# A change to a kernel

A Trainium2 kernel in Tile for eight cores. Each change is traced through the code before it is run; then its result is given, and at the end why.

## The inputs

From the reference program:

~~~python
D_MODEL = 1024
BATCH = 1
SEQ = 512
DEPTH = 2
GRID_W = 64
CTX_LEN = 256
MIX_W = D_MODEL
N_MIXERS = 4
GROUP_W = MIX_W // N_MIXERS
HEAD_DIM = 64
A_HEADS = GROUP_W // HEAD_DIM
A_KV_HEADS = A_HEADS // 2
A_WINDOW = 128
A_BLOCK = 128
B_CHUNK = 128
B_GROUPS = 4
B_GROUP_W = GROUP_W // B_GROUPS
C_POOLS = (2, 4, 8, 16)
C_GROUP_W = GROUP_W // len(C_POOLS)
D_HEADS = GROUP_W // HEAD_DIM
D_WIN_ROWS = 8
D_WIN_COLS = 16
FF_DIM = ((8 * D_MODEL + 3 * 256 - 1) // (3 * 256)) * 256
ROPE_BASE = 10000.0
NORM_EPS = 1e-6
NEG_INF = -1e30
IN_WIDTHS = (A_HEADS * HEAD_DIM, A_KV_HEADS * HEAD_DIM, A_KV_HEADS * HEAD_DIM,
             GROUP_W, GROUP_W,
             GROUP_W,
             D_HEADS * HEAD_DIM, D_HEADS * HEAD_DIM, D_HEADS * HEAD_DIM)
IN_TOTAL = sum(IN_WIDTHS)
kernel_name = "hymba_style_hybrid_dit_block"
_drawn_inputs = setup_float32
def setup_float32(seed: int = 0) -> dict:
    key = jax.random.key(0)
    ks = jax.random.split(key, 24)
    f32 = jnp.float32
    def nrm(k, shape, s):
        return jax.random.normal(k, shape, f32) * s
    D, L = D_MODEL, DEPTH
    return {
        "x": nrm(ks[0], (BATCH, SEQ, D), 1.0),
        "c": nrm(ks[1], (BATCH, D), 1.0),
        "ctx": nrm(ks[2], (BATCH, CTX_LEN, D), 1.0),
        "c_ctx": nrm(ks[3], (D,), 1.0),
        "w_mod": nrm(ks[4], (L, D, 6 * D), 0.5 * D ** -0.5),
        "b_mod": nrm(ks[5], (L, 6 * D), 0.02),
        "g_mix": 1.0 + nrm(ks[6], (L, D), 0.05),
        "g_ffn": 1.0 + nrm(ks[7], (L, D), 0.05),
        "w_in": nrm(ks[8], (L, D, IN_TOTAL), D ** -0.5),
        "w_out": nrm(ks[9], (L, MIX_W, D), MIX_W ** -0.5),
        "a_q_gain": 1.0 + nrm(ks[10], (L, HEAD_DIM), 0.05),
        "a_k_gain": 1.0 + nrm(ks[11], (L, HEAD_DIM), 0.05),
        "a_sink": nrm(ks[12], (L, A_HEADS), 0.5),
        "b_v_gain": 1.0 + nrm(ks[13], (L, GROUP_W), 0.05),
        "b_w_s": nrm(ks[14], (L, B_GROUPS, B_CHUNK, B_CHUNK), B_CHUNK ** -0.5),
        "b_b_s": 1.0 + nrm(ks[15], (L, B_GROUPS, B_CHUNK), 0.02),
        "c_w_pool": nrm(ks[16], (L, len(C_POOLS), C_GROUP_W, C_GROUP_W), C_GROUP_W ** -0.5),
        "c_scale": 1.0 + nrm(ks[17], (L, GROUP_W), 0.1),
        "d_q_gain": 1.0 + nrm(ks[18], (L, HEAD_DIM), 0.05),
        "d_k_gain": 1.0 + nrm(ks[19], (L, HEAD_DIM), 0.05),
        "d_rpb": nrm(ks[20], (L, D_HEADS, 2 * D_WIN_ROWS - 1, 2 * D_WIN_COLS - 1), 0.1),
        "w_gate": nrm(ks[21], (L, D, FF_DIM), D ** -0.5),
        "w_up": nrm(ks[22], (L, D, FF_DIM), D ** -0.5),
        "w_down": nrm(ks[23], (L, FF_DIM, D), FF_DIM ** -0.5),
    }
def setup_float32(seed=0):
    import zlib
    import numpy as np
    out = dict(_drawn_inputs(seed))
    spreads = {}
    factors = {'ctx': 2.943,
     'g_mix': 3.296,
     'g_ffn': 2.693,
     'a_q_gain': 8.0,
     'a_k_gain': 8.0,
     'a_sink': 8.0,
     'b_v_gain': 7.296,
     'b_b_s': 8.0,
     'c_scale': 3.061,
     'd_q_gain': 8.0,
     'd_k_gain': 8.0,
     'd_rpb': 39.765}
    for name, (base, spread) in spreads.items():
        noise = np.random.default_rng([zlib.crc32(name.encode()), seed]).standard_normal(out[name].shape)
        drawn = base * np.exp(spread * noise) if base else spread * noise
        out[name] = __import__('jax').numpy.asarray(drawn.astype(out[name].dtype))
    for name, factor in factors.items():
        out[name] = (out[name] * factor).astype(out[name].dtype)
    return out
def setup_inputs():
    return {k: jnp.asarray(v).astype(jnp.bfloat16) for k, v in setup_float32(0).items()}
~~~

## The kernel

This version passes the check below. Parts that the changes do not touch are left out, as marked.

~~~python
import numpy as np
import concourse.bass as bass
from concourse import mybir
BF = mybir.dt.bfloat16
F32 = mybir.dt.float32
AF = mybir.ActivationFunctionType
OP = mybir.AluOpType
AXL = mybir.AxisListType
AX = ("core_a", "core_b", "hbm")
GRP = [list(range(8))]
NEG = -1e30
def input_shard_spec():
    return {
        "x": (None, AX, None),
        "ctx": (None, AX, None),
        "c": (None, AX),
        "c_ctx": (AX,),
        "w_mod": (None, AX, None),
        "w_gate": (None, None, AX),
        "w_up": (None, None, AX),
        "w_down": (None, AX, None),
    }
def _bf(a):
    import ml_dtypes
    return np.ascontiguousarray(a.astype(ml_dtypes.bfloat16))
# ... lines 26 to 54 left out
    add = np.zeros((2, 128, 896))
    add[0] = np.where(np.abs(j[None, :] - 384 - p[:, None]) <= 128, 0.0, NEG)
    cq = p % 64
    ck = j % 64
    st = np.clip(cq - 8, 0, 48)
    ok = (ck[None, :] >= st[:, None]) & (ck[None, :] < st[:, None] + 16)
    mul[1] = ok
    add[1] = np.where(ok, 0.0, NEG)
# ... lines 63 to 75 left out
    pc = np.zeros((8, 128, 8), np.float32)
# ... lines 77 to 85 left out
def kernel(tc, ins, outs):
    nc = tc.nc
    T = {k: nc.inline_tensor(v, name="tab_" + k) for k, v in _tables().items()}
    from contextlib import ExitStack
    with ExitStack() as es:
        W = es.enter_context(tc.sbuf_pool(name="W", bufs=1))
        A = es.enter_context(tc.sbuf_pool(name="A", bufs=1))
        A2 = es.enter_context(tc.sbuf_pool(name="A2", bufs=2))
        PB = es.enter_context(tc.psum_pool(name="PB", bufs=2))
        PP = es.enter_context(tc.psum_pool(name="PP", bufs=2))
        PC = es.enter_context(tc.psum_pool(name="PC", bufs=2))
        dram = es.enter_context(tc.tile_pool(name="dram", bufs=1, space=bass.MemoryType.DRAM))
        def big():
            return PB.tile([128, 1024], F32, name="S")
        def sp(dt=F32):
            return PP.tile([128, 512 if dt == F32 else 1024], dt, name="pt")
        def sc(dt=F32):
            return PC.tile([128, 512 if dt == F32 else 1024], dt, name="bc")
        def exch(pairs, mode, stream=None, after=()):
            with ExitStack() as st:
                for t in after:
                    st.enter_context(tc.issue_after(t.ins))
                with tc.collective(replica_groups=GRP, shared_outs=[o for o, _, _ in pairs], sems=len(pairs), stream=stream) as cc:
                    for i, (o, s, pat) in enumerate(pairs):
                        inc = cc.remote_dma_broadcast_einops(o, s, remote_sem=cc.sems[i], sizes={"j": 4} if "(j p)" in pat else None, **{mode: pat})
                    for i, (o, s, pat) in enumerate(pairs):
                        cc.wait_inc(cc.sems[i], inc, acquire=[o])
                    return cc.last_trigger
        SYNC = mybir.DependencyInfo(mybir.DependencyClass.Sync, mybir.DependencyReason.DATA)
        gate = [None]
        def ld(out, in_, eng=None):
            d = (eng or nc.sync).dma_start(out=out, in_=in_)
            if gate[0] is not None:
                tc.add_manual_dep(d.ins, gate[0].ins.name, SYNC, reason="bulk load behind the exchange")
            return d
        pidS = nc.sync.partition_id()
# ... lines 122 to 124 left out
        c2 = W.tile([128, 2], BF, name="c2")
        nc.sync.dma_start(out=c2[:, 0:1], in_=ins["c"].rearrange("o d -> d o"))
        nc.scalar.dma_start(out=c2[:, 1:2], in_=ins["c_ctx"][:].rearrange("(d o) -> d o", o=1))
        wm0 = W.tile([128, 6144], BF, name="wm0", tag="wm")
        nc.sync.dma_start(out=wm0[:, 0:2048], in_=ins["w_mod"][0, :, 0:2048])
        cst = W.tile([128, 896], BF, name="cst")
        ident, ones, oblk, flip, rot = [cst[:, i * 128:(i + 1) * 128] for i in range(5)]
        sel = cst[0:4, 640:896].rearrange("p (a b) -> p a b", a=2)
        xsh = W.tile([96, 1024], BF, name="xsh")
        nc.scalar.dma_start(out=xsh[0:64, :], in_=ins["x"][0])
        nc.scalar.dma_start(out=cst[:, 0:256], in_=T["cst"][:, 0:256])
        nc.scalar.dma_start(out=xsh[64:96, :], in_=ins["ctx"][0])
        vecr = W.tile([128, 128], BF, name="vecr")
        cs2 = W.tile([128, 2, 512], F32, name="cs2")
        cosT, sinT = cs2[:, 0, :], cs2[:, 1, :]
        pct = W.tile([128, 8], F32, name="pct")
        band = W.tile([128, 4, 96], BF, name="band")
        msk = W.tile([128, 2, 896], BF, name="msk")
        mulT, addT = msk[:, 0, :], msk[:, 1, :]
        vec2r = W.tile([16, 128], BF, name="vec2r")
        wqkv = [W.tile([128, 8, 192], BF, name=f"wqkv{l}") for l in range(2)]
        wbc = {}
        wo = {}
        wg = [W.tile([128, 8, 352], BF, name=f"wg{l}") for l in range(2)]
        wu = [W.tile([128, 8, 352], BF, name=f"wu{l}") for l in range(2)]
        wd = [W.tile([128, 3, 1024], BF, name=f"wd{l}") for l in range(2)]
        wpool = [W.tile([128, 2, 128], BF, name=f"wpool{l}") for l in range(2)]
        wsr = [W.tile([96, 4, 128], BF, name=f"wsr{l}") for l in range(2)]
        bsr = [W.tile([4, 96], BF, name=f"bsr{l}") for l in range(2)]
        rp = W.tile([15, 2, 128], BF, name="rp")
        scr = dram.tile([2 * 16 * 128], BF, name="scr")
        rT = [W.tile([128, 896], BF, name=f"rT{l}") for l in range(2)]
        skr = W.tile([128, 2, 4], BF, name="skr")
        qoff = pidS * 64 + typ * 1024
        koff = typ * (pidS * 64 + 1280) + (1 - typ) * ((pidS // 2) * 64 + 256)
        voff = typ * (pidS * 64 + 1536) + (1 - typ) * ((pidS // 2) * 64 + 384)
        qoff, koff, voff = [nc.sync.snap(nc.s_assert_within(v, 0, 1984)) for v in (qoff, koff, voff)]
        def load_qkv(l):
            wi = ins["w_in"][l].rearrange("(k p) f -> p k f", p=128)
            ld(wqkv[l][:, :, 0:64], wi[:, :, bass.ds(qoff, 64)])
            ld(wqkv[l][:, :, 64:128], wi[:, :, bass.ds(koff, 64)])
            if l:
                load_v(l)
        def load_v(l):
            ld(wqkv[l][:, :, 128:192], ins["w_in"][l].rearrange("(k p) f -> p k f", p=128)[:, :, bass.ds(voff, 64)])
        def load_uv(l):
            wbc[l] = W.tile([128, 8, 768], BF, name=f"wbc{l}", tag="wbc")
            for h in (1, 0):
                ld(wbc[l][:, :, 256 * h:256 * h + 256], ins["w_in"][l].rearrange("(k p) f -> p k f", p=128)[:, :, 512 + 256 * h:768 + 256 * h])
        def load_c(l):
            ld(wbc[l][:, :, 512:768], ins["w_in"][l].rearrange("(k p) f -> p k f", p=128)[:, :, 1024:1280])
        def load_rpb():
            nc.vector.memset(rp[:], 0.0)
            nc.gpsimd.dma_start(out=rp[:, :, 48:79], in_=ins["d_rpb"][:, bass.ds(pidG % 4, 1)].rearrange("l h a b -> (h a) l b"))
        def load_rT(l, eng):
            for r2 in range(2):
                o = l * 2048 + (1 - r2) * 128
                src = scr[o:o + 1]
                src = bass.AP(tensor=src.tensor, offset=src.offset, ap=[[1, 64], [128, 14], [1, 64]])
                ld(rT[l][r2 * 64:(r2 + 1) * 64, :].rearrange("p (m c) -> p m c", c=64), src, eng)
        def load_small(l):
            ws = ins["b_w_s"][l]
            ld(wsr[l][0:64], ws[:, bass.ds((pidS % 2) * 64, 64), :].rearrange("g p q -> p g q"))
            ld(wsr[l][64:96], ws[:, bass.ds((pidS % 4) * 32, 32), :].rearrange("g p q -> p g q"))
            ld(bsr[l][:, 0:64], ins["b_b_s"][l][:, bass.ds((pidS % 2) * 64, 64)])
            ld(bsr[l][:, 64:96], ins["b_b_s"][l][:, bass.ds((pidS % 4) * 32, 32)])
            nc.gpsimd.memset(wpool[l][:], 0.0)
            for g2 in range(2):
                ld(wpool[l][g2 * 64:(g2 + 1) * 64, :, g2 * 64:(g2 + 1) * 64],
                   ins["c_w_pool"][l].rearrange("(a b) c d -> b c a d", b=2)[g2])
        def load_out(l):
            wo[l] = W.tile([128, 8, 1024], BF, name=f"wo{l}", tag="wo")
            w = ins["w_out"][l]
            ld(wo[l][:, 4:8, :], w[256:768, :].rearrange("(k p) n -> p k n", p=128))
            for half, base in ((0, 0), (1, 768)):
                v = w[base:base + 256, :].rearrange("(R j p) n -> j R p n", R=4, j=4)
                for j in range(4):
                    ld(wo[l][half * 64:(half + 1) * 64, j, :], v[j])
        def load_gu(l):
            ld(wg[l][:], ins["w_gate"][l].rearrange("(k p) f -> p k f", p=128))
            ld(wu[l][:], ins["w_up"][l].rearrange("(k p) f -> p k f", p=128))
        def load_dn(l):
            ld(wd[l][:, 0:2, :], ins["w_down"][l][0:256].rearrange("(k p) f -> p k f", p=128))
            ld(wd[l][0:96, 2, :], ins["w_down"][l][256:352])
        nc.vector.memset(vec2r[:], 0.0)
        load_rpb()
        csr = A.tile([128, 2, 72], F32, name="csr", tag="gx")
        ld(csr[:].rearrange("p a b -> p (a b)"), T["cs"][bass.ds(typ, 1)].rearrange("o p f -> (o p) f"))
        ld(vecr[0:96, :], ins["b_mod"].rearrange("l (k p) -> (l k) p", p=128))
        ld(vecr[96:112, :], ins["g_mix"].rearrange("l (k p) -> (l k) p", p=128))
        ld(vecr[112:128, :], ins["g_ffn"].rearrange("l (k p) -> (l k) p", p=128))
        ld(vec2r[10:12, 0:64], ins["a_q_gain"][:, :])
        ld(vec2r[10:12, 64:128], ins["a_k_gain"][:, :])
        ld(vec2r[12:14, 0:64], ins["d_q_gain"][:, :])
        ld(vec2r[12:14, 64:128], ins["d_k_gain"][:, :])
        ld(vec2r[2:6, :], ins["c_scale"].rearrange("l (k p) -> (l k) p", p=128))
        ld(vec2r[6:10, :], ins["b_v_gain"].rearrange("l (k p) -> (l k) p", p=128))
        ld(cst[:, 256:896], T["cst"][:, 256:896])
        ld(pct[:], T["pc"][bass.ds(pidS, 1)].rearrange("o p f -> (o p) f"))
        sk_ap = ins["a_sink"][:, :]
        ld(skr[:], bass.AP(tensor=sk_ap.tensor, offset=sk_ap.offset, ap=[[0, 128], [4, 2], [1, 4]]))
        ENG = mybir.EngineType
        es.enter_context(tc.manual_schedule(engines={ENG.PE, ENG.Activation, ENG.DVE, ENG.SP}))
        qk = {}
        for tag, Tn in (("x", 512), ("c", 256)):
            qk[tag] = [W.tile([128, Tn], BF, name=f"{a}T{tag}") for a in "qk"]
            for t in qk[tag]:
                nc.vector.memset(t[64:128], 0.0)
        one1 = W.tile([128, 64], BF, name="one1")
        nc.vector.memset(one1[:], 1.0)
        epst = W.tile([128, 1], F32, name="epst")
        nc.vector.memset(epst[:], 1e-6)
        act = nc.scalar.activation
        V = nc.vector
        mm = nc.tensor.matmul
        def lnexp():
            return nc.scalar.preload_act_table_set("natural_log_exp_and_others")
        EPS = 1e-6
        GC = float(np.sqrt(2.0 / np.pi))
        HS = [slice(0, 4), slice(4, 8)]
        last = [None]
        def send(pairs, mode, stream=None):
            last[0] = exch(pairs, mode, stream, after=[last[0]] if last[0] is not None else ())
            return last[0]
        mod = [W.tile([128, 6, 8, 2], F32, name=f"mod{l}") for l in range(2)]
        def modulation(l, wm, s0, s1):
            return mod_send(l, mod_mm(wm, s0, s1), s0, s1)
        def mod_mm(wm, s0, s1):
            n = (s1 - s0) * 8
            ps = sp()
            for i in range(n):
                m = s0 * 8 + i
                mm(ps[:, 2 * i:2 * i + 2], wm[:, m * 128:(m + 1) * 128], cs[:], start=True, stop=True)
            return ps
        def mod_send(l, ps, s0, s1):
            n = (s1 - s0) * 8
            mp = A.tile([128, 2 * n], F32, name=f"mp{l}{s0}", tag="mp")
            V.tensor_copy(mp[:], ps[:, 0:2 * n])
            mg = A.tile([128, 8, 2 * n], F32, name=f"mg{l}{s0}", tag="mg")
            return mg, send([(mg[:], mp[:], "R p f -> S p R f")], "repeat", stream="m")
        def mod_finish(l, mg, s0, s1):
            n = (s1 - s0) * 8
            md = mod[l][:, s0:s1].rearrange("p s k v -> p (s k v)")
            V.tensor_reduce(md, mg[:].rearrange("p r f -> p f r"), AXL.X, OP.add)
            mv = mod[l][:, s0:s1].rearrange("p s k v -> p (s k) v")
            b = vec[:, l * 48 + s0 * 8:l * 48 + s1 * 8].unsqueeze(2).to_broadcast([128, n, 2])
            V.tensor_add(mv, mv, b)
            for s, gb in ((1, 96), (4, 112)):
                if s0 <= s < s1:
                    v = mod[l][:, s]
                    g = vec[:, gb + l * 8:gb + l * 8 + 8].unsqueeze(2).to_broadcast([128, 8, 2])
                    V.scalar_tensor_tensor(v, v, 1.0, g, OP.add, OP.mult)
        def bc(l, s, v, n, h):
            return mod[l][:, s, 4 * h:4 * h + 4, v].unsqueeze(2).to_broadcast([128, 4, n])
        class Norm:
            def __init__(self, l, xt, n, s_sh, s_sc, tag, pads=False, early=False):
                self.l, self.xt, self.n, self.s_sh, self.s_sc, self.tag, self.pads, self.early = l, xt, n, s_sh, s_sc, tag, pads, early
                self.v = 0 if n == 64 else 1
                self.a = A.tile([128, 8, n], F32, name=f"na{self.v}")
                self.sq = A.tile([128, 8, n], BF, name=f"sq{self.v}")
                self.r = A2.tile([128, n], F32, name=f"r{self.v}")
                self.hT = A.tile([128, 8, n], BF, name=f"hT{tag}")
            def half(self, h):
                ks = HS[h]
                act(self.sq[:, ks], self.xt[:, ks], AF.Square)
                if not self.early:
                    e = nc.gpsimd if self.v == 0 else nc.vector
                    e.tensor_tensor(self.a[:, ks], self.xt[:, ks], bc(self.l, self.s_sc, self.v, self.n, h), OP.mult)
            def sums(self):
                ps = sp()
                for k in range(8):
                    mm(ps[:, 0:self.n], ones, self.sq[:, k, :], start=k == 0, stop=k == 7)
                act(self.r[:], ps[:, 0:self.n], AF.Ln, bias=epst[:])
                act(self.r[:], self.r[:], AF.Exp, scale=-0.5)
            def rb(self):
                return self.r[:].unsqueeze(1).to_broadcast([128, 4, self.n])
            def pre(self):
                for h, ks in enumerate(HS):
                    e = nc.gpsimd if self.v == 0 and h else V
                    e.tensor_tensor(self.a[:, ks], self.xt[:, ks], self.rb(), OP.mult)
            def fin(self):
                n, v = self.n, self.v
                H = [A.tile([128, 4, 16 + 8 * n], BF, name=f"H{self.tag}{h}") for h in range(2)]
                prs = []
                for h, ks in enumerate(HS):
                    in1 = bc(self.l, self.s_sc, v, n, h) if self.early else self.rb()
                    V.tensor_tensor(self.a[:, ks], self.a[:, ks], in1, OP.mult)
                    V.tensor_tensor(self.hT[:, ks], self.a[:, ks], bc(self.l, self.s_sh, v, n, h), OP.add)
                    if self.pads:
                        nc.gpsimd.memset(H[h][:, :, 0:8], 0.0)
                        nc.gpsimd.memset(H[h][:, :, 8 + 8 * n:16 + 8 * n], 0.0)
                    prs.append((H[h][:, :, 8:8 + 8 * n], self.hT[:, ks, :], "R p k t -> S p k (R t)"))
                tr = send(prs, "repeat", stream="c" if v else None)
                return self.hT, H, tr
        vec2 = W.tile([128, 16], F32, name="vec2")
        def prep_gain(l, d):
            gq = W.tile([128, 1], F32, name=f"gq{l}")
            g2 = W.tile([128, 1], F32, name=f"g2{l}")
            V.tensor_mul(gq[:], vec2[:, 10 + l:11 + l], pct[:, 5:6])
            V.tensor_mul(g2[:], vec2[:, 12 + l:13 + l], pct[:, 6:7])
            V.tensor_add(gq[:], gq[:], g2[:])
            V.tensor_scalar_mul(gq[0:64], gq[0:64], 0.125)
            rg = W.tile([128, 128], BF, name=f"rg{l}")
            V.tensor_scalar_mul(rg[:], rot, gq[:])
            d.update(gq=gq, rg=rg)
        def prep_bias(l, d):
            TT = W.tile([128, 896], BF, name=f"TT{l}")
            e = V if l else nc.gpsimd
            e.tensor_tensor(TT[:], rT[l][:], mulT, OP.mult)
            if l:
                V.tensor_tensor(TT[:], TT[:], addT, OP.add)
            d.update(TT=TT)
        def prep_sink(l, d):
            skf = W.tile([128, 1], F32, name=f"skf{l}")
            sk = W.tile([128, 1], BF, name=f"sk{l}")
            t4 = W.tile([128, 4], F32, name=f"t4{l}")
            V.tensor_tensor(t4[:], skr[:, l, :], pct[:, 0:4], OP.mult)
            V.tensor_reduce(skf[:], t4[:], AXL.X, OP.add)
            V.tensor_add(sk[:], skf[:], pct[:, 4:5])
            d.update(sk=sk)
        def prep_bc(l, d):
            wsT = W.tile([128, 4, 96], BF, name=f"wsT{l}")
            tp = PB.tile([128, 2048], BF, name="S")
            for g in range(4):
                nc.tensor.transpose(tp[:, g * 96:(g + 1) * 96], wsr[l][:, g, :], ident[0:96, 0:96])
            nc.scalar.copy(wsT[:].rearrange("p g t -> p (g t)"), tp[:, 0:384])
            bsb = W.tile([128, 2, 96], F32, name=f"bsb{l}")
            ps = big()
            for gp in range(2):
                mm(ps[:, gp * 96:(gp + 1) * 96], sel[:, gp, :], bsr[l][:], start=True, stop=True)
            nc.scalar.copy(bsb[:].rearrange("p g t -> p (g t)"), ps[:, 0:192])
            d.update(wsT=wsT, bsb=bsb)
        class QK:
            def __init__(self, l, H, n, pr, tag):
                self.l, self.H, self.n, self.pr = l, H, n, pr
                self.ss = {}
                Tn = 8 * n
                self.ps = [big(), big()] if n == 64 else [sp()]
                self.sq = A.tile([128, Tn], BF, name=f"qsq{n}")
                self.sd = A.tile([128, Tn], F32, name=f"qsd{n}")
                self.q, self.k = qk[tag]
                if n == 64:
                    self.qn = A.tile([128, Tn], BF, name="qn")
                    self.t1 = A.tile([128, Tn], F32, name="t1")
            def p(self, i):
                return self.ps[i][:, 0:256]
            def proj(self, i, ks=range(8)):
                for k in ks:
                    mm(self.p(i), wqkv[self.l][:, k, 0:128], self.H[k // 4][:, k % 4, 8 + 256 * i:264 + 256 * i], start=k == 0, stop=k == 7)
            def square(self, i):
                c = slice(256 * i, 256 * i + 256)
                act(self.sq[:, c], self.p(i), AF.Square)
                if self.n == 64:
                    nc.scalar.copy(self.qn[:, c], self.p(i))
                    V.scalar_tensor_tensor(self.t1[:, c], self.p(i), self.pr["gq"][:], cosT[:, c], OP.mult, OP.mult)
            def sums(self, i):
                c = slice(256 * i, 256 * i + 256)
                ss = self.ss[i] = sp() if self.n == 64 else self.ps[i]
                mm(ss[:, 256:512], oblk, self.sq[:, c], start=True, stop=True)
                if self.n == 64:
                    mm(ss[:, 0:256], self.pr["rg"][:], self.qn[:, c], start=True, stop=True)
                act(self.sd[:, c], ss[:, 256:512], AF.Ln, bias=epst[:])
                act(self.sd[:, c], self.sd[:, c], AF.Exp, scale=-0.5)
            def rope(self, i):
                c = slice(256 * i, 256 * i + 256)
                t2 = A2.tile([128, 256], F32, name="t2")
                V.tensor_tensor(t2[:], self.ss[i][:, 0:256], sinT[:, c], OP.mult)
                V.tensor_tensor(self.t1[:, c], self.t1[:, c], t2[:], OP.add)
            def fin(self, i):
                c = slice(256 * i, 256 * i + 256)
                if self.n == 64:
                    V.tensor_tensor(self.k[0:64, c], self.t1[64:128, c], self.sd[64:128, c], OP.mult)
                    (nc.gpsimd if self.l else V).tensor_tensor(self.q[0:64, c], self.t1[0:64, c], self.sd[0:64, c], OP.mult)
                else:
                    gq = self.pr["gq"]
                    V.scalar_tensor_tensor(self.k[0:64, c], self.p(i)[64:128], gq[64:128], self.sd[64:128, c], OP.mult, OP.mult)
            def finq(self):
                V.scalar_tensor_tensor(self.q[0:64, :], self.p(0)[0:64], self.pr["gq"][0:64], self.sd[0:64, :], OP.mult, OP.mult)
        def v_proj(l, H, n, tag, late=False, v=None):
            nt = 8 * n // 128
            ps = sc()
            for t in range(nt):
                for k in range(8):
                    mm(ps[:, t * 64:(t + 1) * 64], H[k // 4][:, k % 4, 8 + 128 * t:136 + 128 * t],
                       wqkv[l][:, k, 128:192], start=k == 0, stop=k == 7)
            if not late:
                v = A.tile([128, nt, 64], BF, name=f"v{tag}")
            return v, lambda: V.tensor_copy(v[:].rearrange("p a b -> p (a b)"), ps[:, 0:nt * 64])
        class Att:
            def __init__(self, pr, q, kts, vts, TT, asrc, n):
                self.pr, self.q, self.kts, self.vts, self.TT, self.asrc, self.n = pr, q, kts, vts, TT, asrc, n
                self.nk = sum(w for _, w in kts)
                self.S_, self.st, self.P, self.pt, self.PT, self.D, self.rb, self.O = {}, {}, {}, {}, {}, {}, {}, {}
            def S(self, i, js=None):
                if i not in self.S_:
                    self.S_[i] = big() if self.n == 64 else sc()
                S = self.S_[i]
                o = 0
                for j, (kT, w) in enumerate(self.kts):
                    if js is None or j in js:
                        hasb = self.TT is not None and j == 0
                        if hasb:
                            b0 = 384 - 128 * i
                            mm(S[:, o:o + w], flip, self.TT[:, b0:b0 + w], start=True, stop=False)
                        mm(S[:, o:o + w], self.q[:, i * 128:(i + 1) * 128], kT[:, 0:w], start=not hasb, stop=True)
                    o += w
                if js is None or len(self.kts) - 1 in js:
                    mm(S[:, o:o + 1], ident, self.pr["sk"][:], start=True, stop=True)
            def mx(self, i):
                st = self.st[i] = A.tile([128, 4], F32, name=f"st{i}")
                V.tensor_reduce(st[:, 0:1], self.S_[i][:, 0:self.nk + 1], AXL.X, OP.max, negate=True)
            def ex(self, i):
                st, nk = self.st[i], self.nk
                P = self.P[i] = A2.tile([128, nk + 1], BF, name=f"P{self.n}")
                act(P[:], self.S_[i][:, 0:nk + 1], AF.Exp, bias=st[:, 0:1], accum_out=st[:, 1:2])
            def T(self, i):
                nkt = self.nk // 128
                pt = self.pt[i] = sp(BF) if self.n == 64 else PB.tile([128, 2048], BF, name="S")
                P = self.P[i]
                for kt in range(nkt):
                    nc.tensor.transpose(pt[:, kt * 128:(kt + 1) * 128], P[:, kt * 128:(kt + 1) * 128], ident)
                self.PT[i] = [A2.tile([128, nkt // 2, 128], BF, name=f"PT{self.n}{h}") for h in range(2)]
            def cp(self, i, h):
                if h >= 2:
                    pv = self.pt[i][:, 0:self.nk].rearrange("p (a b) -> p a b", b=128)
                    for g in range(2):
                        (V.tensor_copy if h == 2 else nc.scalar.copy)(self.PT[i][g][:], pv[:, 3 * g:3 * g + 3])
                    return
                nkt = self.nk // 128
                hs = slice(0, nkt // 2) if h == 0 else slice(nkt // 2, nkt)
                pv = self.pt[i][:, 0:self.nk].rearrange("p (a b) -> p a b", b=128)
                (nc.scalar.copy if h else V.tensor_copy)(self.PT[i][h][:], pv[:, hs])
            def dv(self, *js):
                for i in js:
                    V.reciprocal(self.st[i][:, 2:3], self.st[i][:, 1:2])
                for i in js:
                    D = self.D[i] = A2.tile([128, 128], BF, name="D")
                    V.tensor_scalar_mul(D[:], ident, self.st[i][:, 2:3])
            def pv(self, i, late=False):
                O = self.O[i] = sc() if self.n == 64 else big()
                for kt, (v, vi) in enumerate(self.vts):
                    mm(O[0:64, 0:128], v[:, vi, :], self.PT[i][2 * kt // len(self.vts)][:, kt % (len(self.vts) // 2), :], start=kt == 0, stop=kt == len(self.vts) - 1)
                mm(O[0:64, 128:256], one1[:], self.D[i][:], start=True, stop=True)
                if not late:
                    self.den(i)
            def den(self, i):
                O = self.O[i]
                rb = self.rb[i] = A2.tile([64, 128], F32, name="rb")
                (V.tensor_copy if self.n == 64 and i < 1 else nc.scalar.copy)(rb[:], O[0:64, 128:256])
            def out(self, i):
                nd = 128 // self.n
                V.tensor_tensor(self.asrc[:, i * nd:(i + 1) * nd, :], self.O[i][0:64, 0:128].rearrange("p (s t) -> p s t", s=nd),
                                self.rb[i][:].rearrange("p (s t) -> p s t", s=nd), OP.mult)
            def send(self, tag):
                att = A.tile([128, 4, self.n], BF, name=f"att{tag}", tag=f"att{self.n}")
                tr = send([(att[:], self.asrc[:], "R (j p) S t -> S (R p) j t")], "rearrange", stream="c" if self.n == 32 else None)
                return att, tr
        class Mix:
            def __init__(self, l, pr, hT, H, n):
                self.l, self.pr, self.hT, self.H, self.n = l, pr, hT, H, n
                self.o = 0 if n == 64 else 64
                self.gx = A.tile([128, 256 + 2 * n], F32, name=f"gx{n}", tag="gx")
                self.g = A.tile([128, 256 + 2 * n], F32, name=f"gv{n}", tag=f"gv{n}")
            def uv(self):
                l, n, H = self.l, self.n, self.H
                dv = 2 if n == 64 else 4
                ps = self.ps = sc()
                for k in range(8):
                    mm(ps[:, 0:256], H[k // 4][:, k % 4, bass.ds((pidT // dv) * 128 + 8, 128)], wbc[l][:, k, 256:512], start=k == 0, stop=k == 7)
                if n == 32:
                    self.u()
            def u(self):
                l, n, ps = self.l, self.n, self.ps
                for m in range(2):
                    for k in range(8):
                        mm(ps[:, 256 + m * n:256 + m * n + n], wbc[l][:, k, m * 128:(m + 1) * 128], self.hT[:, k, :], start=k == 0, stop=k == 7)
            def raw(self):
                ps = self.ps[:, 0:256 + 2 * self.n]
                nc.scalar.copy(self.gx[:], ps)
                act(self.g[:], ps, AF.Square)
            def p1(self, e):
                e.tensor_scalar(self.g[:], self.g[:], -2 * 0.044715 * GC, -2 * GC, OP.mult, OP.add)
                e.tensor_tensor(self.g[:], self.g[:], self.gx[:], OP.mult)
            def p1b(self):
                V.tensor_scalar_min(self.g[:], self.g[:], 43.0)
            def sig(self, i):
                if i == 1:
                    act(self.g[:], self.g[:], AF.Ln, bias=1.0)
                else:
                    act(self.g[:], self.g[:], AF.Exp, scale=1.0 if i == 0 else -1.0)
            def p2(self, e):
                for c in (slice(0, 256), slice(256, 256 + 2 * self.n)):
                    e.tensor_tensor(self.g[:, c], self.g[:, c], self.gx[:, c], OP.mult)
            def c(self):
                w = self.n + 16
                cps = sp() if self.n == 64 else big()
                for k in range(8):
                    mm(cps[0:w, 0:256], self.H[k // 4][:, k % 4, bass.ds(pidT * self.n, w)], wbc[self.l][:, k, 512:768], start=k == 0, stop=k == 7)
                self.cin = A.tile([w, 256], BF, name=f"cin{w - 16}")
                nc.scalar.copy(self.cin[:], cps[0:w, 0:256])
            def ln1(self):
                bs = A.tile([128, 6], F32, name=f"bst{self.n}")
                V.bn_stats(bs[:], self.g[:, 0:256])
                mv = A.tile([128, 4], F32, name=f"bmv{self.n}")
                V.bn_aggr(mv[:, 0:2], bs[:])
                self.mv = mv
            def ln2(self):
                mv = self.mv
                act(mv[:, 2:3], mv[:, 1:2], AF.Ln, bias=epst[:])
                act(mv[:, 3:4], mv[:, 2:3], AF.Exp, scale=-0.5)
            def vhat(self):
                mv = self.mv
                vh = self.vh = A.tile([128, 256], BF, name=f"vh{self.n}")
                V.tensor_scalar(vh[:], self.g[:, 0:256], mv[:, 0:1], mv[:, 3:4], OP.subtract, OP.mult)
            def pool(self):
                n, o = self.n, self.o
                pps = big()
                for g in range(4):
                    mm(pps[(g % 2) * 64:(g % 2) * 64 + 64, (g // 2) * n:(g // 2) * n + n],
                       self.cin[:, g * 64:(g + 1) * 64], band[0:n + 16, g, o:o + n], start=True, stop=True)
                pT = self.pT = A.tile([128, 2, n], BF, name=f"pT{n}")
                nc.scalar.copy(pT[:].rearrange("p a b -> p (a b)"), pps[:, 0:2 * n])
            def zp(self):
                l, n = self.l, self.n
                ops_ = (sc() if n == 64 else big())[:, 0:2 * n]
                for gp in range(2):
                    mm(ops_[:, gp * n:gp * n + n], wpool[l][:, gp, :], self.pT[:, gp, :], start=True, stop=True)
                mb = self.mb = A.tile([128, 4, n], BF, name=f"mb{n}")
                for gp in range(2):
                    act(mb[:, 2 + gp, :], ops_[:, gp * n:gp * n + n], AF.Copy, scale=vec2[:, 2 + 2 * l + gp:3 + 2 * l + gp])
            def z(self):
                l, n, o = self.l, self.n, self.o
                zv = (sp() if n == 64 else big())[:, 0:2 * n].rearrange("p (m t) -> p m t", m=2)
                for g in range(4):
                    mm(zv[(g % 2) * 64:(g % 2) * 64 + 64, g // 2, :], self.vh[:, g * 64:(g + 1) * 64],
                       self.pr["wsT"][:, g, o:o + n], start=True, stop=True)
                mb = self.mb
                zt = A.tile([128, 2, n], F32, name=f"zt{n}", tag="gx")
                for gp in range(2):
                    V.scalar_tensor_tensor(zt[:, gp, :], zv[:, gp, :], vec2[:, 6 + 2 * l + gp:7 + 2 * l + gp],
                                           self.pr["bsb"][:, gp, o:o + n], OP.mult, OP.add)
                V.tensor_tensor(mb[:, 0:2, :], zt[:], self.g[:, 256:256 + 2 * n].rearrange("p (m t) -> p m t", m=2), OP.mult)
        class Out:
            def __init__(self, l, mb, xt, n, tag):
                self.l, self.mb, self.xt, self.n = l, mb, xt, n
                self.v = 0 if n == 64 else 1
                self.x1 = A.tile([128, 8, n], F32, name=f"x1{tag}", tag=f"x1{n}")
                self.ps = [big()[:, 0:4 * n].rearrange("p (d t) -> p d t", d=4) for _ in range(2)]
            def mbpart(self, kks):
                for h in range(2):
                    for d in range(4):
                        dt = 4 * h + d
                        for kk in kks:
                            mm(self.ps[h][:, d], wo[self.l][:, kk, dt * 128:(dt + 1) * 128], self.mb[:, kk - 4, :],
                               start=kk == 6 and d == 0, stop=False, skip_group_check=True)
            def attpart(self, att, h):
                for d in range(4):
                    dt = 4 * h + d
                    for kk in range(4):
                        mm(self.ps[h][:, d], wo[self.l][:, kk, dt * 128:(dt + 1) * 128], att[:, kk, :], start=False, stop=kk == 3, skip_group_check=True)
                ks = HS[h]
                V.tensor_tensor(self.x1[:, ks], self.ps[h], bc(self.l, 2, self.v, self.n, h), OP.mult)
                V.tensor_tensor(self.x1[:, ks], self.x1[:, ks], self.xt[:, ks], OP.add)
        class FFN:
            def __init__(self, l, H, n, xt, chunks=None):
                self.l, self.H, self.n, self.xt = l, H, n, xt
                self.v = 0 if n == 64 else 1
                self.Tn = 8 * n
                self.av = A.tile([128, 3, self.Tn], BF, name=f"act{n}")
                self.x2 = A.tile([128, 8, n], F32, name="x2x" if n == 64 else "x2c")
                self.chunks = chunks or [[0, 1, 2, 3], [4, 5, 6, 7]]
                self.dst = []
                self.ps = {}
                self.t = {}
            def up(self, f, w):
                M = 128 if f < 2 else 96
                if self.n == 64:
                    p = self.ps[f, w] = sc() if w else sp()
                elif w:
                    p = self.ps[f, 1] = self.pair[:, 256:512]
                else:
                    self.pair = sc()
                    p = self.ps[f, 0] = self.pair[:, 0:256]
                wt = (wg, wu)[w][self.l]
                for k in range(8):
                    mm(p[0:M, 0:self.Tn], wt[:, k, f * 128:f * 128 + M], self.H[k // 4][:, k % 4, 8:8 + self.Tn], start=k == 0, stop=k == 7)
            def up2(self, f):
                p = [sp(), sc()]
                for h in range(2):
                    for w in range(2):
                        self.ps[f, w] = p[w]
                        for k in range(4 * h, 4 * h + 4):
                            mm(p[w][:, 0:self.Tn], (wg, wu)[w][self.l][:, k, f * 128:(f + 1) * 128], self.H[h][:, k % 4, 8:8 + self.Tn], start=k == 0, stop=k == 7)
            def silu(self, f):
                M = 128 if f < 2 else 96
                t = self.t[f] = A2.tile([128, self.Tn], BF, name=f"sg{self.n}")
                act(t[0:M], self.ps[f, 0][0:M, 0:self.Tn], AF.Silu)
            def gate(self, f):
                M = 128 if f < 2 else 96
                V.tensor_tensor(self.av[0:M, f, :], self.ps[f, 1][0:M, 0:self.Tn], self.t[f][0:M], OP.mult)
            def down(self, c, d):
                ch = self.chunks[c]
                if d == 0:
                    self.src = A.tile([128, 8, len(ch), self.n], BF, name=f"ds{self.n}{c}", tag=f"ds{self.n}{c}" if c < 2 else f"ds32{c - 2}")
                dt = ch[d]
                ps = sp() if d % 2 else sc()
                for f in range(3):
                    M = 128 if f < 2 else 96
                    mm(ps[:, 0:self.Tn], wd[self.l][0:M, f, dt * 128:(dt + 1) * 128], self.av[0:M, f, :], start=f == 0, stop=f == 2)
                (nc.scalar.copy if d % 2 else V.tensor_copy)(self.src[:, :, d, :], ps[:, 0:self.Tn].rearrange("p (s t) -> p s t", s=8))
            def a2a(self, c):
                dst = A.tile([128, 8, len(self.chunks[c]), self.n], BF, name=f"dd{self.n}{c}", tag=f"dd{self.n}{c}" if c < 2 else f"dd32{c - 2}")
                self.dst.append(dst)
                return send([(dst[:], self.src[:], "R p S d t -> S p R d t")], "rearrange",
                            stream="c" if self.n == 32 else (None, "b", "d", "e")[c])
            def reduce(self, c, dst=None):
                ch = self.chunks[c]
                n, x2, dc = self.n, self.x2, len(ch)
                ps = big()
                for r in range(8):
                    mm(ps[:, 0:dc * n], ident, self.dst[c][:, r].rearrange("p d t -> p (d t)"), start=r == 0, stop=r == 7)
                for o in range(0, dc, 4):
                    ks = slice(ch[o], ch[o] + min(4, dc))
                    m = ks.stop - ks.start
                    g = mod[self.l][:, 5, ks, self.v].unsqueeze(2).to_broadcast([128, m, n])
                    V.tensor_tensor(x2[:, ks], ps[:, o * n:(o + m) * n].rearrange("p (d t) -> p d t", d=m), g, OP.mult)
                    V.tensor_tensor(x2[:, ks] if dst is None else dst, x2[:, ks], self.xt[:, ks], OP.add)
        def warm(n, alloc=sc):
            ps = alloc()
            for _ in range(n):
                mm(ps[:, 0:512], ident, cst[:, 0:512], start=True, stop=True)
        cs = W.tile([128, 2], BF, name="cs")
        act(cs[:], c2[:], AF.Silu)
        lnexp()
        mg, trm = modulation(0, wm0, 0, 2)
        nc.scalar.dma_start(out=scr[:].rearrange("(l a b) -> a l b", l=2, a=16)[0:15], in_=rp[:])
        for i in range(2):
            with tc.issue_after(trm.ins):
                nc.gpsimd.tensor_tensor(cs2[:, i, :].rearrange("p (a b) -> p a b", a=8), csr[:, i, 0:8].unsqueeze(2).to_broadcast([128, 8, 64]),
                                        csr[:, i, 8:72].unsqueeze(1).to_broadcast([128, 8, 64]), OP.add)
        xT = A.tile([128, 8, 64], F32, name="xT0")
        xTc = A.tile([128, 8, 32], F32, name="xT0c")
        tp = sc(BF)
        for k in range(8):
            nc.tensor.transpose(tp[:, k * 96:(k + 1) * 96], xsh[:, k * 128:(k + 1) * 128], ident[0:96, 0:96])
        tv = tp[:, 0:768].rearrange("p (k t) -> p k t", k=8)
        V.tensor_copy(xT[:], tv[:, :, 0:64])
        V.tensor_copy(xTc[:], tv[:, :, 64:96])
        nx = Norm(0, xT, 64, 0, 1, "x", True, True)
        ncx = Norm(0, xTc, 32, 0, 1, "c", True, True)
        for h in range(2):
            nx.half(h)
        for h in range(2):
            ncx.half(h)
        nx.sums()
        ncx.sums()
        tp = sc(BF)
        nc.tensor.transpose(tp[:, 0:128], vecr[:], ident)
        vec = W.tile([128, 128], F32, name="vec")
        V.tensor_copy(vec[:], tp[:, 0:128])
        tp = sc(BF)
        nc.tensor.transpose(tp[:, 0:16], vec2r[:], ident[0:16, 0:16])
        prs = [dict(), dict()]
        warm(15)
        nx.pre()
        mod_finish(0, mg, 0, 2)
        hTx, Hx, trx = nx.fin()
        V.tensor_copy(vec2[:], tp[:, 0:16])
        prep_gain(0, prs[0])
        ncx.pre()
        hTc, Hc, trc = ncx.fin()
        gate[0] = trm
        load_qkv(0)
        gate[0] = trx
        prep_sink(0, prs[0])
        load_v(0)
        load_rT(0, nc.sync)
        ld(msk[:].rearrange("p a b -> p (a b)"), T["msk"][bass.ds(typ, 1)].rearrange("o p f -> (o p) f"))
        load_uv(0)
        gate[0] = trc
        load_c(0)
        ld(wm0[:, 2048:6144], ins["w_mod"][0, :, 2048:6144])
        load_small(0)
        ld(band[:].rearrange("p a b -> p (a b)"), T["band"][bass.ds(pidS, 1)].rearrange("o p g f -> (o p) (g f)"))
        load_out(0)
        nop = lambda: None
        def qkv(l, Hx, Hc, hTx, pr):
            qx = QK(l, Hx, 64, pr, "x")
            for h in range(2):
                for i in range(2):
                    qx.proj(i, range(4 * h, 4 * h + 4))
                    if h:
                        qx.square(i)
            for i in range(2):
                qx.sums(i)
            for i in range(2):
                qx.rope(i)
                qx.fin(i)
            vx, cx = v_proj(l, Hx, 64, "x")
            qc = QK(l, Hc, 32, pr, "c")
            qc.proj(0)
            qc.square(0)
            qc.sums(0)
            if l == 0:
                warm(5)
            qc.fin(0)
            cx()
            if l == 0:
                V.tensor_tensor(pr["TT"][:], pr["TT"][:], addT, OP.add)
                qc.finq()
            vc = A.tile([128, 2, 64], BF, name="vc")
            mx = Mix(l, pr, hTx, Hx, 64)
            mx.uv()
            vts = [(vc, i) for i in range(2)]
            at = Att(pr, qx.q, [(qx.k, 512), (qc.k, 256)], [(vx, i) for i in range(4)] + vts, pr["TT"], asrc, 64)
            return at, qc, vts, mx, lambda: v_proj(l, Hc, 32, "c", True, vc)[1]()
        def attention(at, mx, vcf, f):
            at.S(0)
            mx.u()
            mx.raw()
            mx.p1(nc.gpsimd)
            at.S(1)
            at.mx(0)
# ... lines 748 to 766 left out
            at.dv(0, 1)
            at.pv(0, True)
            at.cp(2, 2)
            mx.sig(2)
            mx.p2(nc.gpsimd)
            at.pv(1, True)
            at.den(0)
            at.out(0)
            at.T(3)
            at.den(1)
            at.dv(2, 3)
            at.cp(3, 2)
            at.out(1)
            f()
            mx.ln1()
            at.pv(2)
            mx.ln2()
            at.out(2)
            mx.pool()
            mx.vhat()
            at.pv(3)
            at.out(3)
        pr = prs[0]
        prep_bias(0, pr)
        asrc = A.tile([64, 8, 64], BF, name="asrc")
        asrcc = A.tile([64, 8, 32], BF, name="asrcc")
        at, qc, vcl, mx, vcf = qkv(0, Hx, Hc, hTx, pr)
        atc = Att(pr, qc.q, [(qc.k, 256)], vcl, None, asrcc, 32)
        later = []
        def f0():
            later.append(modulation(0, wm0, 2, 6)[0])
            prep_bc(0, pr)
        attention(at, mx, vcf, f0)
        wm1 = W.tile([128, 6144], BF, name="wm1", tag="wm")
        def load_wm1(h):
            ld(wm1[:, h * 2048:(h + 1) * 2048], ins["w_mod"][1, :, h * 2048:(h + 1) * 2048])
        att, tra = at.send("x0")
        mx.zp()
        mx.z()
        warm(2)
        gate[0] = tra
        load_gu(0)
        ox = Out(0, mx.mb, xT, 64, "x0")
        ox.mbpart((6, 7))
        ox.mbpart((4, 5))
        mod_finish(0, later[0], 2, 6)
        atc.S(0)
        atc.S(1)
        for i in range(2):
            atc.mx(i)
            atc.ex(i)
        nx = Norm(0, ox.x1, 64, 3, 4, "x")
        for h in range(2):
            ox.attpart(att, h)
            nx.half(h)
        mxc = Mix(0, pr, hTc, Hc, 32)
        mxc.uv()
        nx.sums()
        mxc.raw()
        _, H2x, trx = nx.fin()
        gate[0] = trx
        for h in range(3):
            load_wm1(h)
# ... lines 830 to 834 left out
        mxc.p1b()
        prep_gain(1, prs[1])
        prep_sink(1, prs[1])
        mxc.sig(0)
        mxc.sig(1)
        mxc.sig(2)
        mxc.p2(V)
        mxc.ln1()
        mxc.ln2()
        mxc.vhat()
        fx = FFN(0, H2x, 64, ox.x1)
        warm(10)
        fx.up2(0)
        fx.silu(0)
# ... lines 849 to 852 left out
        fx.up(1, 0)
        fx.gate(0)
        for i in range(2):
            atc.pv(i)
            atc.out(i)
        attc, _ = atc.send("c0")
        fx.silu(1)
        prep_bias(1, prs[1])
        mxc.c()
        fx.up(1, 1)
# ... lines 863 to 866 left out
        mxc.z()
        fx.gate(1)
        mod_finish(1, mg1, 0, 6)
        fx.up(2, 0)
# ... lines 871 to 874 left out
        ncx = Norm(0, oc.x1, 32, 3, 4, "c")
# ... lines 876 to 883 left out
        gate[0] = trc
# ... lines 885 to 888 left out
        def up_x(fx, f):
            fx.up(f, 0)
            fx.silu(f)
            fx.up(f, 1)
            fx.gate(f)
        def down(F):
            for c, ch in enumerate(F.chunks):
                for d in range(len(ch)):
                    F.down(c, d)
                F.a2a(c)
        def up_c(f):
            fc.up(f, 0)
            fc.up(f, 1)
            fc.silu(f)
            fc.gate(f)
# ... lines 904 to 912 left out
        nx = Norm(1, fx.x2, 64, 0, 1, "x", True)
# ... lines 914 to 924 left out
        hTx, Hx, trx = nx.fin()
        warm(3)
        fc.reduce(0)
        ncx = Norm(1, fc.x2, 32, 0, 1, "c")
# ... lines 929 to 935 left out
        gate[0] = trc
# ... lines 937 to 939 left out
        pr = prs[1]
        warm(2)
        at, _, _, mx, vcf = qkv(1, Hx, Hc, hTx, pr)
# ... lines 943 to 945 left out
        gate[0] = tra
# ... lines 947 to 953 left out
        nx = Norm(1, ox.x1, 64, 3, 4, "x")
# ... lines 955 to 967 left out
        gate[0] = None
        ogs = []
        xbs = []
        def red(c):
            xbs.append(A2.tile([128, 2, 64], BF, name="xb"))
            fx.reduce(c, xbs[c][:])
        def fin(c):
            tp = sc(BF)
            for k in range(2):
                nc.tensor.transpose(tp[0:64, k * 128:(k + 1) * 128], xbs[c][:, k, :], ident)
            osrc = A2.tile([64, 256], BF, name="osrc")
            (nc.scalar.copy if c < 3 else V.tensor_copy)(osrc[:], tp[0:64, 0:256])
            og = W.tile([64, 8, 256], BF, name=f"og{c}", tag=("wm", "wo", "wbc", "wg0")[c])
            send([(og[:], osrc[:], "R p f -> S p R f")], "repeat", stream=("o", "p", "q", "r")[c])
            ogs.append(og)
# ... lines 983 to 993 left out
~~~

## The check

Each version is built for the chip and then run in the instruction-level simulator with its race detector on. The run must end, and the outputs must be finite and agree with the reference within bounds. A version can fail by a data race, a semaphore race, a deadlock, NaN or inf, wrong values, a read of memory that it has not written, or a refusal by the build. The simulator fills memory that was never written with NaN and refuses most reads of bytes that still belong to an earlier tile. Tile gives a tile its slot at its first write; tiles of one tag take their slots in the order in which the code first writes them, while other ready work may be reordered; a deadlock over slots is found when the kernel is built. The race detector takes semaphore waits and drains, with what follows from them, as order. Queue order serves between TensorE's matmuls and transposes, except in the row-tile case below; on another engine it does not order a compute instruction's write after an earlier compute instruction's read, whatever the distance. It also counts as data races, when nothing orders them, two engines on one PSUM bank and 32-partition quadrant, reads included; two matmuls from different row tiles of one tiling mode into one bank and quadrant; and two Pool instructions in which different Q7 cores both read or both write the same 16 partitions, the cores being counted from each operand's start partition. A wait on an engine's compute instruction covers its earlier compute instructions. Most reads of SBUF or PSUM bytes last written under another tensor's name are refused, padding included.

## Change 1, to the kernel above

~~~diff
--- before.py
+++ after.py
@@ -213,16 +213,7 @@
         ld(vecr[0:96, :], ins["b_mod"].rearrange("l (k p) -> (l k) p", p=128))
         ld(vecr[96:112, :], ins["g_mix"].rearrange("l (k p) -> (l k) p", p=128))
         ld(vecr[112:128, :], ins["g_ffn"].rearrange("l (k p) -> (l k) p", p=128))
-        ld(vec2r[10:12, 0:64], ins["a_q_gain"][:, :])
-        ld(vec2r[10:12, 64:128], ins["a_k_gain"][:, :])
-        ld(vec2r[12:14, 0:64], ins["d_q_gain"][:, :])
-        ld(vec2r[12:14, 64:128], ins["d_k_gain"][:, :])
-        ld(vec2r[2:6, :], ins["c_scale"].rearrange("l (k p) -> (l k) p", p=128))
-        ld(vec2r[6:10, :], ins["b_v_gain"].rearrange("l (k p) -> (l k) p", p=128))
         ld(cst[:, 256:896], T["cst"][:, 256:896])
-        ld(pct[:], T["pc"][bass.ds(pidS, 1)].rearrange("o p f -> (o p) f"))
-        sk_ap = ins["a_sink"][:, :]
-        ld(skr[:], bass.AP(tensor=sk_ap.tensor, offset=sk_ap.offset, ap=[[0, 128], [4, 2], [1, 4]]))
         ENG = mybir.EngineType
         es.enter_context(tc.manual_schedule(engines={ENG.PE, ENG.Activation, ENG.DVE, ENG.SP}))
         qk = {}
@@ -394,10 +385,12 @@
                 c = slice(256 * i, 256 * i + 256)
                 if self.n == 64:
                     V.tensor_tensor(self.k[0:64, c], self.t1[64:128, c], self.sd[64:128, c], OP.mult)
-                    (nc.gpsimd if self.l else V).tensor_tensor(self.q[0:64, c], self.t1[0:64, c], self.sd[0:64, c], OP.mult)
                 else:
                     gq = self.pr["gq"]
                     V.scalar_tensor_tensor(self.k[0:64, c], self.p(i)[64:128], gq[64:128], self.sd[64:128, c], OP.mult, OP.mult)
+            def finx(self, i):
+                c = slice(256 * i, 256 * i + 256)
+                (nc.gpsimd if self.l else V).tensor_tensor(self.q[0:64, c], self.t1[0:64, c], self.sd[0:64, c], OP.mult)
             def finq(self):
                 V.scalar_tensor_tensor(self.q[0:64, :], self.p(0)[0:64], self.pr["gq"][0:64], self.sd[0:64, :], OP.mult, OP.mult)
         def v_proj(l, H, n, tag, late=False, v=None):
@@ -459,7 +452,10 @@
                     V.reciprocal(self.st[i][:, 2:3], self.st[i][:, 1:2])
                 for i in js:
                     D = self.D[i] = A2.tile([128, 128], BF, name="D")
-                    V.tensor_scalar_mul(D[:], ident, self.st[i][:, 2:3])
+                    if self.n == 64 and i >= 2:
+                        act(D[:], ident, AF.Copy, scale=self.st[i][:, 2:3])
+                    else:
+                        V.tensor_scalar_mul(D[:], ident, self.st[i][:, 2:3])
             def pv(self, i, late=False):
                 O = self.O[i] = sc() if self.n == 64 else big()
                 for kt, (v, vi) in enumerate(self.vts):
@@ -676,25 +672,35 @@
             nx.half(h)
         for h in range(2):
             ncx.half(h)
-        nx.sums()
-        ncx.sums()
         tp = sc(BF)
         nc.tensor.transpose(tp[:, 0:128], vecr[:], ident)
         vec = W.tile([128, 128], F32, name="vec")
         V.tensor_copy(vec[:], tp[:, 0:128])
-        tp = sc(BF)
-        nc.tensor.transpose(tp[:, 0:16], vec2r[:], ident[0:16, 0:16])
+        mod_finish(0, mg, 0, 2)
+        nx.sums()
+        ncx.sums()
         prs = [dict(), dict()]
         warm(15)
         nx.pre()
-        mod_finish(0, mg, 0, 2)
         hTx, Hx, trx = nx.fin()
-        V.tensor_copy(vec2[:], tp[:, 0:16])
-        prep_gain(0, prs[0])
         ncx.pre()
         hTc, Hc, trc = ncx.fin()
         gate[0] = trm
         load_qkv(0)
+        gate[0] = None
+        ld(vec2r[10:12, 0:64], ins["a_q_gain"][:, :])
+        ld(vec2r[10:12, 64:128], ins["a_k_gain"][:, :])
+        ld(vec2r[12:14, 0:64], ins["d_q_gain"][:, :])
+        ld(vec2r[12:14, 64:128], ins["d_k_gain"][:, :])
+        ld(vec2r[2:6, :], ins["c_scale"].rearrange("l (k p) -> (l k) p", p=128))
+        ld(vec2r[6:10, :], ins["b_v_gain"].rearrange("l (k p) -> (l k) p", p=128))
+        ld(pct[:], T["pc"][bass.ds(pidS, 1)].rearrange("o p f -> (o p) f"))
+        sk_ap = ins["a_sink"][:, :]
+        ld(skr[:], bass.AP(tensor=sk_ap.tensor, offset=sk_ap.offset, ap=[[0, 128], [4, 2], [1, 4]]))
+        tp = sc(BF)
+        nc.tensor.transpose(tp[:, 0:16], vec2r[:], ident[0:16, 0:16])
+        V.tensor_copy(vec2[:], tp[:, 0:16])
+        prep_gain(0, prs[0])
         gate[0] = trx
         prep_sink(0, prs[0])
         load_v(0)
@@ -717,20 +723,24 @@
                         qx.square(i)
             for i in range(2):
                 qx.sums(i)
-            for i in range(2):
-                qx.rope(i)
-                qx.fin(i)
-            vx, cx = v_proj(l, Hx, 64, "x")
             qc = QK(l, Hc, 32, pr, "c")
+            qx.rope(0)
+            qx.fin(0)
+            qx.finx(0)
+            qx.rope(1)
             qc.proj(0)
             qc.square(0)
             qc.sums(0)
+            vx, cx = v_proj(l, Hx, 64, "x")
             if l == 0:
-                warm(5)
+                warm(3)
+            qx.fin(1)
             qc.fin(0)
+            if l == 0:
+                V.tensor_tensor(pr["TT"][:], pr["TT"][:], addT, OP.add)
+            qx.finx(1)
             cx()
             if l == 0:
-                V.tensor_tensor(pr["TT"][:], pr["TT"][:], addT, OP.add)
                 qc.finq()
             vc = A.tile([128, 2, 64], BF, name="vc")
             mx = Mix(l, pr, hTx, Hx, 64)
@@ -780,12 +790,12 @@
             f()
             mx.ln1()
             at.pv(2)
-            mx.ln2()
             at.out(2)
             mx.pool()
+            at.pv(3)
+            mx.ln2()
+            at.out(3)
             mx.vhat()
-            at.pv(3)
-            at.out(3)
         pr = prs[0]
         prep_bias(0, pr)
         asrc = A.tile([64, 8, 64], BF, name="asrc")
~~~

### Trace

1. The hunks in order.
   - Hunk 1 takes nine `ld` calls (six into `vec2r`, then `pct` and `skr`) out of the first SP batch.
   - Hunk 2 splits `QK.fin`: the query product for n=64 becomes `finx(i)`.
   - Hunk 3 makes `dv` build `D` with `act(..., AF.Copy, scale=...)` for n=64 and i>=2.
   - Hunk 4 moves the `vec` transpose and `mod_finish(0, mg, 0, 2)` before `nx.sums()`. The nine loads, the `vec2r` transpose, the `vec2` copy and `prep_gain(0)` go after `load_qkv(0)`, with `gate[0] = None`. Tag `bc` is touched.
   - Hunk 5 reorders `qkv`: rope, fin, the context projection, `v_proj`, `warm(3)` for `warm(5)`, and the `TT` add. Tags `pt` and `bc` are touched.
   - Hunk 6 moves `ln2`, `pv(3)`, `out(3)` and `vhat` inside `attention`.

2. Moved loads: does anything read `vec2r`, `pct`, `skr` or `vec2` before the new place? `vec2r` is read only by `nc.tensor.transpose(tp[:, 0:16], vec2r[:], ident[0:16, 0:16])`, now below the loads. `pct` is read by `prep_gain` and `prep_sink`, `skr` by `prep_sink`, and `vec2` by `prep_gain`, `zp` and `z`; all stand later. The Norm code reads `vec` and `mod` only. Rows 0-1 and 14-15 of `vec2r` come from `nc.vector.memset(vec2r[:], 0.0)`, still ahead of the loads in code, so writes precede reads under the same names.

3. Can the new SP place form a cycle? SP has a manual order: two `load_qkv(0)` DMAs gated on `trm`, nine ungated loads, then loads gated on `trx`. `trm` needs `mp`, copied by DVE from the modulation matmuls, and nothing there needs the nine loads. `trx` needs `nx.fin()`, which needs `mod`, `r` and `xT`. On PE the `vec2r` transpose comes after `warm(15)` and both `sums`; on DVE the `vec2` copy comes after both `fin` calls. So a stalled transpose delays neither `trx` nor `trc`, and the waits all point backwards.

4. `mod_finish` before `nx.pre`: it reads `vec[:, 0:16]` and `vec[:, 96:104]`. `V.tensor_copy(vec[:], tp[:, 0:128])` now stands just above it. DVE stops until `mg` arrives; could `nx.sums()` be needed for that arrival? `mg` depends on the first collective alone, and the sums run on PE and ACT. `nx.pre()` then finds `r` ready.

5. Slots of `pt` at the start: modulation `ps`, `nx.sums`, `ncx.sums`. The third takes the first's slot, freed by the `mp` copy, which DVE issues before `mod_finish`. Slots of `bc`: the `xT` transpose (768 bf16 columns), `vec`, `warm`, then `vec2r`. `warm` takes the slot that the two `V.tensor_copy` calls to `xT` and `xTc` free, and `vec2r` takes the next free one. Every releasing copy precedes on DVE, and the `vec2r` slot is released by the `vec2` copy, which waits only on the transpose.

6. Is `finx` always called where `fin` was? In `qkv`, `qx.fin(0)`, `qx.finx(0)`, `qx.fin(1)` and `qx.finx(1)` all appear, for l=0 and l=1. `finx(0)` covers `q[0:64, 0:256]` and `finx(1)` covers `q[0:64, 256:512]`. Both read `t1` after `rope(i)` of the same i. Rows 64-127 of `q` stay at the memset zero. For l=1 it runs on GpSimd with SBUF operands only, at start partition 0. `qc` never calls `finx`; its query comes from `finq`, l=0 only. No column is lost.

7. `qkv` slots: `QK(l, Hc, 32, ...)` is constructed earlier, but its `sp()` tile takes a slot only at `qc.proj(0)`. `pt` order of first writes is `ss[0]`, `ss[1]`, `qc.ps[0]`, unchanged. `qc.proj(0)` needs `ss[0]` released: readers are the ACT `Ln` and `rope(0)`, both issued before. `rope(1)` frees `ss[1]` for the next user. `qc.sums(0)` writes columns 256-511 of the same bank after `square(0)` read 0-255; the cleared bits there matter to no open group, since the projection has finished at k=7.

8. `bc` in `qkv`: `v_proj` `ps`, `warm(3)`, `mx.uv`. Previously the order was the same with `warm(5)`. `cx()` reads the `v_proj` bank after `finx(1)` on DVE; the `uv` tile can use the warm slot meanwhile, and the later `vcf`/S tiles wait on `cx`, which itself waits on PE work already issued. Could DVE stall on something behind it? `fin(1)` needs `sd` from ACT; `qc.fin(0)` needs `sd` of `qc.sums(0)`, ACT work issued after `square(0)`; `TT` needs the GpSimd product of `prep_bias(0)`. All are earlier in code.

9. The `TT` add for l=0 moves ahead of `finx(1)` and `cx`. Its reader is `at.S(i)`, later. It runs once.

10. `dv` on ACT: `ident` is bf16 SBUF, `D` bf16 SBUF [128,128], and the scale is an fp32 [128,1] slice of `st`, the same operand form that `zp` gives with `vec2`. The Trainium skill on ScalarE says that an ACTIVATE computes func(scale*in+bias) with pointer scales and that copy sits in every table set. Reciprocals for i=2,3 stand first on DVE, so Tile gives ACT a wait. Result 1/sum on the diagonal, rounded to bf16 as before.

11. Slots of `D`: two. `D[2]` needs `pv(0)` finished and `D[3]` needs `pv(1)` finished. PE issues both before `T(3)`. ACT has `den(1)` before `D[2]`; `den(1)` needs `pv(1)`, whose operands precede. The exponentials that fill `st[:,1:2]` for tiles 2 and 3 lie in the left-out lines of `attention`, untouched by the diff; the old DVE reciprocals needed them at the same place. ACT's next printed work comes after, with no cycle.

12. Hunk 6: `ln1` writes `mv[:,0:2]`, `ln2` writes `mv[:,2:4]` on ACT, `vhat` reads `mv[:,0:1]` and `mv[:,3:4]`. New order is `ln1`, `pv(2)`, `out(2)`, `pool`, `pv(3)`, `ln2`, `out(3)`, `vhat`. `vhat` still follows `ln2`, and `z` with `vh` follows `attention`. `pv(3)` takes a `bc` slot freed by `out(1)`, issued long before. `pool` takes a `big` slot and is released by its ACT copy, before `den(3)`. ACT has nothing in that run that needs a later DVE instruction.

13. Forecast. Growth in memory is nil, as every tile keeps its tag and shape. The riskiest new access is the late `vec2r` chain into `prep_gain(0)`; it is closed by the nine `ld` lines standing before the transpose, with no term in `trm`, `trx` or `trc` that needs them. The hidden middle of `attention` leaves a small doubt about ACT order only. A pass is expected.

Verdict before the run: it passes the check (chance of passing: 90 in 100).

### Result

The version passed the check.

## Why change 1 passed

A near version read memory that it had not written, or went out of bounds:

~~~text
concourse.bass_interp.WorkerFailure: Worker process crashed during simulation: 1 (exit code 1), 2 (exit code 1), 3 (exit code 1), 4 (exit code 1), 5 (exit code 1), 6 (exit code 1), 7 (exit code 1), 8 (exit code 1)
Worker 1 raised RuntimeError: Attempt to read data for sbuf tensor cst_125 (id: 8) accessed memory that's partially uninitialized
(The other workers' errors are in this exception's `raised`, and on stderr.)
~~~

From that version to this one:

~~~diff
--- before.py
+++ after.py
@@ -214,4 +214,5 @@
         ld(vecr[96:112, :], ins["g_mix"].rearrange("l (k p) -> (l k) p", p=128))
         ld(vecr[112:128, :], ins["g_ffn"].rearrange("l (k p) -> (l k) p", p=128))
+        ld(cst[:, 256:896], T["cst"][:, 256:896])
         ENG = mybir.EngineType
         es.enter_context(tc.manual_schedule(engines={ENG.PE, ENG.Activation, ENG.DVE, ENG.SP}))
@@ -694,5 +695,4 @@
         ld(vec2r[2:6, :], ins["c_scale"].rearrange("l (k p) -> (l k) p", p=128))
         ld(vec2r[6:10, :], ins["b_v_gain"].rearrange("l (k p) -> (l k) p", p=128))
-        ld(cst[:, 256:896], T["cst"][:, 256:896])
         ld(pct[:], T["pc"][bass.ds(pidS, 1)].rearrange("o p f -> (o p) f"))
         sk_ap = ins["a_sink"][:, :]
~~~

It holds because the moved block leaves behind the one load that early code needs. `ld(cst[:, 256:896], T["cst"][:, 256:896])` keeps its place in the first SP batch. Until it runs, only `cst[:, 0:256]` is written, by the ACT DMA. `warm` then streams `cst[:, 0:512]`, and `warm(15)` stands before `nx.pre()`, well ahead of the relocated loads.

The near version put that load after `warm(15)`, among the relocated ones. Its message names tensor `cst_125` and "partially uninitialized". That fits `warm(15)` as the likely reader: of its 512 columns, 256 were written and 256 to 511 were not. The message does not name the instruction. The two versions differ in that load's place alone.

The loads that do move have later readers. `vec2r` feeds the transpose placed below its loads, `pct` and `skr` feed `prep_gain` and `prep_sink`, and `vec2` is copied after that transpose. The deciding rule is the check's: most reads of SBUF bytes before their write are refused, and the dependency that Tile itself draws for a read can only reach a write that already stands earlier in the code. On a chip the `warm` product is never read, so stale columns there would likely not change an output (not run).

The trace in hindsight. The forecast was right. Step 2 decided it, by matching each moved tensor to its first reader. It never names `cst`, the load left in place beside them, whose move the near run shows to fail; the trace thus misses that risk. Its remark that the Norm code reads `vec` and `mod` only is too narrow: `mod_finish` is what reads `vec`, and `Norm.sums` also reads `ones`, columns 128 to 255 of `cst`.

Steps 1, 3 and 13 are false in a count: "nine `ld` calls", "nine ungated loads" and "the nine `ld` lines". The diff moves eight: six into `vec2r`, one into `pct`, one into `skr`. The conclusions do not depend on it. Step 8 says too much of S tiles: `at.S` takes its tile from `big()`, tag `S`, and only `atc.S` takes one of tag `bc`.

Steps 11 and 12 rest partly on left-out lines of `attention`. The pass settles those doubts about ACT order and slots, and the slot doubts of steps 5, 7 and 8, in the build and the simulator.

To carry over. When loads move later in a kernel, list for each one every reader that now precedes it, warm-up matmuls that stream a constant tile included, and compare the exact column range each reader takes with what is already written.
